# A change to a kernel

A Trainium2 kernel in raw Bass. Each change is traced through the code before it is run; then its result is given, and at the end why.

## The inputs

From the reference program:

~~~python
D_MODEL = 1024
BATCH = 1
SEQ = 512
DEPTH = 2
HEAD_DIM = 64
N_MEM = 256
MEM_HEADS = 4
CROSS_WIDTH = MEM_HEADS * HEAD_DIM
MIX_WIDTH = 12 * HEAD_DIM
ATTN_WIDTH = MIX_WIDTH + CROSS_WIDTH
EPS = 1e-6
NEG = -1e30
MLA_HEADS = 12
MLA_Q_RANK = 384
MLA_KV_RANK = 256
MLA_NOPE = 64
MLA_ROPE = 32
MLA_V = 64
MLA_QK = MLA_NOPE + MLA_ROPE
ROPE_THETA = 10000.0
Q_BLOCK = 128
MLA_IN = MLA_Q_RANK + MLA_KV_RANK + MLA_ROPE + CROSS_WIDTH
SWA_Q_HEADS = 12
SWA_KV_HEADS = 4
SWA_GROUP = SWA_Q_HEADS // SWA_KV_HEADS
WINDOW = 128
SWA_IN = (SWA_Q_HEADS + 2 * SWA_KV_HEADS) * HEAD_DIM + CROSS_WIDTH
D_FF = 4 * D_MODEL
N_MLA_LAYERS = (DEPTH + 1) // 2
N_SWA_LAYERS = DEPTH // 2
DEPTH_2 = 1
CONV_WIDTH_A = D_MODEL // 2
CONV_K = 3
N_HEADS = 8
N_KV_GROUPS = 2
HEADS_PER_GROUP = N_HEADS // N_KV_GROUPS
ATTN_WIDTH_2 = N_HEADS * HEAD_DIM
KV_WIDTH = N_KV_GROUPS * HEAD_DIM
CMP_BLOCK = 32
CMP_STRIDE = 16
SEL_BLOCK = 64
N_SEL = 16
WINDOW_2 = 512
N_NSA_BRANCH = 3
D_FF_2 = 2816
def setup_inputs(seed=0):
    out = dict(first_inputs(seed))
    for name, value in second_inputs(seed + 1).items():
        if name != "x":
            out[name + "_2"] = value
    return out
def setup_inputs(seed=0):
    import zlib
    import numpy as np
    out = dict(_drawn_inputs(seed))
    spreads = {}
    factors = {'attn_norm_g': 5.722,
     'mem_norm_g': 8.0,
     'mla_q_norm_g': 8.0,
     'mla_kv_norm_g': 8.0,
     'swa_sinks': 21.64,
     'norm1_g_2': 3.039,
     'q_norm_g_2': 31.841,
     'k_norm_g_2': 32.543,
     'cmp_k_pe_2': 23.021,
     'cmp_v_pe_2': 31.632,
     'norm2_g_2': 14.154,
     'ffn_conv_b_2': 20.921}
    for name, (base, spread) in spreads.items():
        noise = np.random.default_rng([zlib.crc32(name.encode()), seed]).standard_normal(out[name].shape)
        drawn = base * np.exp(spread * noise) if base else spread * noise
        out[name] = __import__('jax').numpy.asarray(drawn.astype(out[name].dtype))
    for name, factor in factors.items():
        out[name] = (out[name] * factor).astype(out[name].dtype)
    return out
~~~

## The kernel

This version passes the check below. Parts that the changes do not touch are left out, as marked.

~~~python
import math
from contextlib import ExitStack
import numpy as np
import concourse.bass as bass
from concourse import mybir
F32 = mybir.dt.float32
F32R = mybir.dt.float32r
I32 = mybir.dt.int32
ALU = mybir.AluOpType
ACT = mybir.ActivationFunctionType
AXX = mybir.AxisListType.X
P = 128
S = 512
NT = S // P
D = 1024
KD = D // P
# ... lines 17 to 19 left out
HD = 64
NH = 12
# ... lines 22 to 31 left out
NCH = 4
# ... lines 33 to 45 left out
SCALE = HD ** -0.5
# ... lines 47 to 57 left out
GAIN, NGAIN = columns([
    ("attn0", KD), ("attn1", KD), ("mlp0", KD), ("mlp1", KD), ("mem", KD), ("final", KD), ("c_kv", KKV),
    ("c_q", KQ), ("norm1", KD), ("norm2", KD), ("q", 1), ("k_cmp", 1), ("k_sel", 1), ("k_win", 1),
    ("conv_a", 3 * 4), ("ffn_conv", 3 * FF2), ("ffn_b", FF2), ("sinks", NH), ("pe_k", 16), ("pe_v", 16)])
class Plan:
    def __init__(self):
        self.steps, self.tile0, self.out0 = {}, {}, {}
# ... lines 65 to 67 left out
        self.steps[name] = [(self.tiles + t, c, w, k, self.outs + o) for t, c, w, k, o in steps]
# ... lines 69 to 73 left out
        for i, (t, _, _, _, o) in enumerate(every):
# ... lines 75 to 79 left out
        self.out_mark = {o: count[i] for o, i in last_out.items()}
        self.out_tile = {o: every[i][0] for o, i in last_out.items()}
        at = 0
        for name, steps in self.steps.items():
# ... lines 84 to 98 left out
    mem = []
# ... lines 100 to 107 left out
    mlp = []
# ... lines 109 to 126 left out
SPLIT_AT, NSPLIT = columns([("in0", 2), ("mem", 4), ("in1", 10), ("in2", 6)])
NORMS = [("in0", KD), ("mem", KD), ("c_kv", KKV), ("c_q", KQ), ("mlp0", KD), ("in1", KD), ("mlp1", KD),
         ("final", KD), ("norm1", KD), ("norm2", KD)]
# ... lines 130 to 135 stand in the diff
    step = fn(1) - fn(0)
    assert all(fn(j) == fn(0) + j * step for j in range(n - 1))
    return i * step + fn(0) if step else fn(0)
class Order:
    def __init__(self, eng, sem):
        self.eng, self.sem, self.n, self.more = eng, sem, 0, 0
    def step(self, ins):
        ins.then_inc(self.sem, 1)
        self.n += 1
    def wait(self):
        self.eng.wait_ge(self.sem, self.more + self.n)
    def then(self, ins):
        self.step(ins)
        self.wait()
# ... lines 150 to 161 left out
def program(nc, stream, gains, consts, x, mem, pos_rows, pos_cols, cmp_w1, cmp_w2, out):
    plan = PLAN
    ctx = ExitStack()
    with ctx:
        def tensor(stack, name, shape, dt=F32):
            row = 4 * math.prod(shape[1:])
            return stack.enter_context(nc.sbuf_tensor(name, shape, dt, align_bytes=32 if row % 2048 else 2048))
        X = tensor(ctx, "X", [P, KD, S])
        XH = tensor(ctx, "XH", [P, KD, S], F32R)
        XL = tensor(ctx, "XL", [P, KD, S], F32R)
        RAW = tensor(ctx, "RAW", [P, RING, TW])
        WH = tensor(ctx, "WH", [P, RING, TW], F32R)
        WL = tensor(ctx, "WL", [P, RING, TW], F32R)
        ACC = tensor(ctx, "ACC", [P, S])
# ... lines 176 to 181 stand in the diff
        SM = tensor(ctx, "SM", [P, 54])
        POSI = tensor(ctx, "POSI", [P, 2, NT], I32)
        VAR, STD, RCOL, POSQ = SM[:, 0:4], SM[:, 4:8], SM[:, 8:12], SM[:, 12:16]
        LEAST, SUM, RS = SM[:, 16:24], SM[:, 24:32], SM[:, 32:40]
        SINK, CB = SM[:, 40:52], SM[:, 52:54]
        BANK = [ctx.enter_context(nc.psum_tensor(f"bank{i}", [P, S], F32)) for i in range(8)]
        with ExitStack() as block1:
            KMH = tensor(block1, "KMH", [P, 2, MH, NMEM], F32R)
            KML = tensor(block1, "KML", [P, 2, MH, NMEM], F32R)
            KMV = tensor(block1, "KMV", [P, 2, NMEM])
            VM = tensor(block1, "VM", [P, 2, 2, MH * HD])
            PROB1 = tensor(block1, "PROB1", [P, 4, S])
            PT1 = tensor(block1, "PT1", [P, 2, S])
# ... lines 195 to 202 stand in the diff
                with ExitStack() as early:
# ... lines 204 to 211 left out
            with ExitStack() as mlp:
                HH = tensor(mlp, "HH", [P, CH, S], F32R)
                HL = tensor(mlp, "HL", [P, CH, S], F32R)
# ... lines 215 to 220 stand in the diff
                K1L = tensor(swa, "K1L", [P, NKV, S], F32R)
                V1 = tensor(swa, "V1", [P, NT, NKV * HD])
# ... lines 223 to 229 stand in the diff
            with ExitStack() as before:
# ... lines 231 to 240 stand in the diff
                    KNL = tensor(q_k_v, "KNL", [P, 2, NG, S], F32R)
                    VN = tensor(q_k_v, "VN", [P, NT, 2 * P])
                    VC = tensor(q_k_v, "VC", [P, 4, P])
                    PROB2 = tensor(q_k_v, "PROB2", [P, 2, S])
# ... lines 245 to 247 left out
                    PEW = tensor(q_k_v, "PEW", [P, 2, HD])
                    UP = tensor(q_k_v, "UP", [P, S + 2])
                    KC = tensor(q_k_v, "KC", [HD, 64])
                    KCT = tensor(q_k_v, "KCT", [HD, 2, 64])
                    KCH = tensor(q_k_v, "KCH", [P, NG, 32], F32R)
                    KCL = tensor(q_k_v, "KCL", [P, NG, 32], F32R)
                    CS = tensor(q_k_v, "CS", [P, 3, 32])
# ... lines 255 to 269 left out
        def signal(name):
            if name not in signals:
                signals[name] = ctx.enter_context(nc.semaphore(name))
            return signals[name]
        raw_in = [signal(f"raw_in{j}") for j in range(RING)]
        hi_done, lo_done = signal("hi_done"), signal("lo_done")
        products_done = signal("products_done")
        drained = signal("drained")
        consts_in, mem_in = signal("consts_in"), signal("mem_in")
        x_in = [signal(f"x_in{j}") for j in range(RING)]
        squared, added = signal("squared"), signal("added")
        sums_done, std_done = signal("sums_done"), signal("std_done")
        diag_done, scale_done = signal("diag_done"), signal("scale_done")
        scale_used = signal("scale_used")
        def const(name, a=0, n=1):
            return CT[:, CONST[name] + a:CONST[name] + a + n]
        def gain(name, j=0):
            if name == "final_norm1":
                return GF[:, j:j + 1]
            return GV[:, GAIN[name] + j:GAIN[name] + j + 1]
        IDENT, ONES, TRI = const("ident", 0, P), const("ones", 0, P), const("tri", 0, S)
        def blk(t, n=1):
            return slice(t * P, (t + n) * P)
# ... lines 293 to 339 left out
                    for j in range(t.shape[1] if len(t.shape) == 3 else 1)]
# ... lines 341 to 346 stand in the diff
            for u in units:
# ... lines 348 to 359 left out
        for o in list(range(CHANNELS + 12)) + [LAST_V]:
# ... lines 361 to 367 stand in the diff
            def load(n, slot, source):
# ... lines 369 to 371 left out
            for j in range(RING):
                sp.dma_start(X[:, 2 * j:2 * j + 2, :], x[:, 2 * j:2 * j + 2, :]).then_inc(x_in[j], 16)
# ... lines 374 to 425 left out
        def _(pe):
            def product(dst, lhs, rhs, start, stop):
# ... lines 428 to 434 stand in the diff
                o0 = first[0][4] if o0 is None else o0
                for j, (t, c, w, k, o, mark, start, stop) in enumerate(first):
                    if start and o >= RING:
                        pe.wait_ge(drained, over(lambda n: steps_of(n)[j][4] - RING + 1, i, dense.n))
                    if ready and (r := ready(o - o0, k, i)) is not None and r[2] not in seen:
                        seen.add(r[2])
                        pe.wait_ge(r[0], r[1])
                    if t not in tiles_seen:
                        tiles_seen.add(t)
                        pe.wait_ge(lo_done, over(lambda n: steps_of(n)[j][0] + 1, i, dense.n))
                    weights = WH[:, t % RING, c:c + w], WL[:, t % RING, c:c + w]
                    bank = BANK[o % RING]
                    if o - o0 in token_major:
                        tok = token_major[o - o0]
                        ins = product(bank[:, 0:w], [a[:, blk(tok)] for a in act(o - o0, k)], weights, start, stop)
                    else:
# ... lines 451 to 476 stand in the diff
                units, prob, pt = ATTENTION[name]
                for sem, value in ready:
                    pe.wait_ge(sem, value)
                rotated = name == "mla"
                n, ns, nt = len(units), len(SCORES), len(TURNED)
                for i in range(n + VALUE_LAG):
                    if i < n:
                        u = units[i]
                        if i >= ns:
# ... lines 486 to 491 stand in the diff
                        ins.then_inc(signal(name + "_scores"), 1)
# ... lines 493 to 520 left out
            def heads_ready(name):
                return lambda o, k, i: (signal(name + "_lo"), 2 * k + 2, k)
# ... lines 523 to 563 left out
                def step():
                    pe.wait_ge(signal("q0_copied"), h + 1)
                    if h >= 2:
                        pe.wait_ge(signal("q0_rotated_read"), h - 1)
                    else:
                        pe.wait_ge(signal("key_placed"), 16)
                    pe.matmul(BANK[6 + h % 2][0:QK, :], const("rot96", 0, QK)[0:QK, :], TMP[0:QK, h % 2, :],
                              start=True, stop=True).then_inc(signal("q0_rotated"), 1)
                return step
            dense(lambda _: plan.steps["up0"], 0,
                  lambda o, k: (XH[:, k if o < 14 else KKV + k, :], XL[:, k if o < 14 else KKV + k, :]),
                  token_major={6 + b: b for b in range(8)} | {10 + b: b for b in range(4)},
                  ready=lambda o, k, i: (signal("c_lo"), (k if o < 14 else KKV + k) + 1, (k, o < 14)),
# ... lines 577 to 590 stand in the diff
                first = 32 * (j % 3)
                pe.matmul(BANK[6 - j // 3][first:first + 32, :], const("head_rows", 0, 32), ACC[:], start=True,
# ... lines 593 to 606 left out
            def compress(step):
# ... lines 608 to 626 left out
                else:
# ... lines 628 to 635 stand in the diff
                for b in range(NT):
                    ins = pe.transpose(BANK[4][:, 24 * b:24 * b + 24], GATE_ROWS[:, blk(b)], IDENT[0:24, 0:24])
                ins.then_inc(signal("gate_turned"), 1)
            def cmp_scores(_):
                pe.wait_ge(signal("kc_done"), 1)
                pe.wait_ge(signal("split_lo"), SPLIT_AT["in2"] + 6)
# ... lines 642 to 689 left out
        def _(act):
# ... lines 691 to 699 left out
            def keep_ahead(o, tiles=AHEAD):
                while ahead[0] <= min(plan.out_tile[o] + tiles, plan.tiles - 1):
                    n = ahead[0]
                    hi_part(lambda c: n, 0)
                    ahead[0] += 1
# ... lines 705 to 709 left out
            def split_q(ready, src, dst):
                act.wait_ge(*ready)
                for half in range(2):
                    rows = slice(HD * half, HD * half + HD)
                    ins = act.activation(dst[rows, half, :], src[rows, :], ACT.Copy)
                ins.then_inc(signal("split_hi"), 1)
            def split_k(ready, src, dst):
                act.wait_ge(*ready)
                for half in range(2):
                    for to in range(2):
                        ins = act.activation(dst[HD * to:HD * to + HD, half, :], src[HD * half:HD * half + HD, :],
# ... lines 721 to 728 stand in the diff
            def std(norm, tokens=S):
                act.wait_ge(signal("var_done"), NORM_NO[norm] + 1)
                act.activation(STD[:, 0:tokens // P], VAR[:, 0:tokens // P], ACT.Sqrt).then_inc(std_done, 1)
# ... lines 732 to 741 stand in the diff
                        act.wait_ge(signal(name + "_turned"), j + 1)
                        if j >= len(pt):
                            act.wait_ge(signal(name + "_values"), j - len(pt) + 1)
                        act.activation(pt[j % len(pt)][:, 0:u.nk], BANK[TURNED[j % len(TURNED)]][:, 0:u.nk],
                                       ACT.Copy).then_inc(signal(name + "_pt"), 1)
                    if i < n:
                        u = units[i]
                        row, c = prob[i % len(prob)][:, u.terms], i % 8
                        act.wait_ge(signal(name + "_biased"), i + 1)
                        act.activation(row, row, ACT.Exp, scale=-1.0, bias=LEAST[:, c:c + 1],
                                       accum_out=SUM[:, c:c + 1]).then_inc(signal(name + "_exp"), 1)
                    j = i - VALUE_LAG - 1
                    if j >= 0 and units[j].head_end:
                        u = units[j]
                        act.wait_ge(signal(name + "_values"), j + 1)
                        act.activation(u.head_end[0], BANK[HEAD_OUT[u.head % 2]][u.out_rows, :], ACT.Copy
                                       ).then_inc(signal(name + "_hi"), 1)
            def output_projection(stage, norm, x_stage, own_operand=False, meanwhile=None):
                o0 = plan.out0[stage]
                for m in range(KD):
                    keep_ahead(o0 + m)
# ... lines 763 to 778 stand in the diff
                    for m in range(CH + 1):
                        if m < CH:
                            out_of = lambda c: o0 + 16 * c + m
                            keep(m)
                            act.wait_ge(products_done, over(lambda c: plan.out_mark[out_of(c)], i))
# ... lines 784 to 788 left out
                        if m >= 1:
                            act.wait_ge(drained, over(lambda c: o0 + 16 * c + m, i))
                            act.activation(HH[:, m - 1, :], AB[:, (m - 1) % 2, :], ACT.Copy
# ... lines 792 to 804 stand in the diff
                        keep_ahead_in_loop(o0 + 16 + m, i, 1, 16, NCH)
# ... lines 806 to 890 left out
            def split_keys_of_layer_1():
                for j in range(2):
                    split_k((drained, memo + 4 + j + 1), KMV[:, j, :], KMH[:, 1, 2 * j:2 * j + 2, :])
            output_projection("wo0", "mlp0", "mlp0", meanwhile=split_keys_of_layer_1)
            mlp("mlp0", "in1", "attn1", "in1")
            act.dma_start(POSB1[:], pos_rows[0]).then_inc(signal("pos1_in"), 16)
# ... lines 897 to 924 stand in the diff
                if j:
                    act.wait_ge(signal("head_sums"), j)
                else:
                    act.wait_ge(scale_done, NORM_NO["norm1"] + 1)
                act.activation(ACC[:], R32[:, j, :], ACT.Square).then_inc(signal("head_squares"), 1)
# ... lines 930 to 939 stand in the diff
# ... lines 940 to 983 left out
            def ffn_body(i, keep, first=False):
                for j in range(2):
# ... lines 986 to 994 left out
                    dst = H2H[:, 2 * i + j, :] if isinstance(i, int) else \
# ... lines 996 to 1001 left out
            for m in range(KD):
                keep_ahead(plan.out0["ffn_down"] + m)
        @block.vector
# ... lines 1005 to 1024 stand in the diff
                else:
                    dve.tensor_scalar(VAR[:, 0:nt], BANK[4][:, 0:nt], 1.0 / width, EPS, ALU.mult, ALU.add
                                      ).then_inc(signal("var_done"), 1)
                dve.wait_ge(std_done, n + 1)
                if of_normed:
                    own.then(dve.reciprocal(STD[:, 0:nt], STD[:, 0:nt]))
                    own.then(dve.tensor_tensor(RCOL[:, 0:nt], RCOL[:, 0:nt], STD[:, 0:nt], ALU.mult))
                else:
                    own.then(dve.reciprocal(RCOL[:, 0:nt], STD[:, 0:nt]))
                for t in range(nt):
                    ins = dve.tensor_scalar(diagonal[:, blk(t)], IDENT, RCOL[:, t:t + 1], factor, ALU.mult, ALU.mult)
# ... lines 1036 to 1045 stand in the diff
                dve.scalar_tensor_tensor(XL[:, m, :], X[:, m, :], gain(norm_gain, m), XH[:, m, :].bitcast(F32),
                                         ALU.mult, ALU.subtract).then_inc(signal(stage + "_x_lo"), 1)
            def output(o):
                dve.wait_ge(products_done, plan.out_mark[o])
                return BANK[o % RING]
            def both_halves(o, dst, j, by=None, factor=1.0):
                bank = output(o)
                for half in range(2):
# ... lines 1054 to 1056 left out
                    else:
                        ins = dve.scalar_tensor_tensor(dst[:, 2 * j + half, :], bank[rows, :], factor, by[rows, :],
# ... lines 1059 to 1062 left out
            def split_value(o, n, dst, by=None, factor=1.0):
                bank = output(o)
                if n >= 4:
                    dve.wait_ge(signal("split_lo"), n - 3)
                if by is None:
                    ins = dve.tensor_copy(dst, bank[:, 0:dst.shape[-1]])
                else:
                    ins = dve.scalar_tensor_tensor(dst, bank[:], factor, by[:], ALU.mult, ALU.mult)
                ins.then_inc(drained, 1)
            def split_lo_q(n, src, dst):
                dve.wait_ge(signal("split_hi"), n + 1)
                own.step(dve.tensor_tensor(dst[HD:P, 0, :], src[0:HD, :], dst[0:HD, 0, :].bitcast(F32), ALU.subtract))
                dve.tensor_tensor(dst[0:HD, 1, :], src[HD:P, :], dst[HD:P, 1, :].bitcast(F32), ALU.subtract
                                  ).then_inc(signal("split_lo"), 1)
            def split_lo_k(n, src, hi, lo):
                dve.wait_ge(signal("split_hi"), n + 1)
                for half in range(2):
                    rows = slice(HD * half, HD * half + HD)
                    for to in range(2):
                        ins = dve.tensor_tensor(lo[HD * to:HD * to + HD, half, :], src[rows, :],
# ... lines 1083 to 1086 left out
            def angles(pos, posf, inv, angle, turns, cos, sin, done, parts=(0, 1)):
                c1 = TWO_PI_PARTS
                if 0 in parts:
                    own.then(dve.tensor_copy(posf, pos))
                    own.then(dve.tensor_scalar(angle, posf, inv, None, ALU.mult))
                for dst, quarter in [((cos, 0.25), (sin, 0.0))[part] for part in parts]:
                    own.then(dve.tensor_scalar(turns, angle, 1.0 / (2 * np.pi), quarter, ALU.mult, ALU.add))
                    own.then(dve.tensor_scalar(turns, turns, MAGIC, -MAGIC, ALU.add, ALU.add))
                    own.then(dve.scalar_tensor_tensor(dst, turns, -c1[0], angle, ALU.mult, ALU.add))
                    own.then(dve.scalar_tensor_tensor(dst, turns, -c1[1], dst, ALU.mult, ALU.add))
# ... lines 1097 to 1106 stand in the diff
                        dve.wait_ge(signal(name + "_scores"), i + 1)
# ... lines 1108 to 1130 left out
                                          ).then_inc(signal(name + "_lo"), 1)
# ... lines 1132 to 1152 stand in the diff
                    static = isinstance(i, int)
# ... lines 1154 to 1169 left out
                    for m in range(KD + 1):
                        if m < KD:
                            out_of = lambda c: o0 + 16 * c + 8 + m
                            dve.wait_ge(products_done, over(lambda c: plan.out_mark[out_of(c)], i))
# ... lines 1174 to 1177 left out
                            dve.wait_ge(drained, over(lambda c: out_of(c) + 1, i))
# ... lines 1179 to 1190 stand in the diff
            for m in range(KD):
# ... lines 1192 to 1216 left out
                    dve.scalar_tensor_tensor(TMP[:, m % 2, 0:NMEM], MEM[:, m, :], gain("mem", m), ACC[:, 0:NMEM],
                                             ALU.mult, ALU.mult).then_inc(signal("mem_scaled"), 1)
# ... lines 1219 to 1309 left out
            s1 = SPLIT_AT["in1"]
# ... lines 1311 to 1314 left out
                                  ).then_inc(drained, 1)
# ... lines 1316 to 1322 stand in the diff
                own.step(dve.tensor_scalar(DIST[:, b, lo_:2 * P], POSF1[:, k0:k0 + 2 * P - lo_], -1.0,
                                           POSQ[:, b:b + 1], ALU.mult, ALU.add))
            own.wait()
            for b in range(NT):
                lo_ = P if b == 0 else 0
                ins = dve.tensor_tensor(DIST[:, b, lo_:2 * P], DIST[:, b, lo_:2 * P], const("band", lo_, 2 * P - lo_),
                                        ALU.add)
                if b < NT - 1:
                    own.step(ins)
# ... lines 1332 to 1372 stand in the diff
                    for b in range(NT):
# ... lines 1374 to 1376 left out
                bank = output(in2 + o)
                if o in (6, 7):
                    for g in range(NG):
                        rows = slice(HD * g, HD * g + HD)
                        own.step(dve.tensor_tensor(KCS[0:HD, o - 6, g, :], bank[rows, :], RBC[rows, :], ALU.mult))
                        ins = dve.tensor_tensor(KCS[HD:P, o - 6, g, 0:S - 1], bank[rows, 1:S], RBC[rows, 1:S], ALU.mult)
# ... lines 1383 to 1500 left out
            for what, j in IN2:
                if what not in ("sum", "split", "cmp_turn"):
# ... lines 1503 to 1516 stand in the diff
            for m in range(KD):
                if m:
                    dve.wait_ge(signal("mix_lo"), m)
                for g in range(2):
                    dve.tensor_tensor(TMP[:, g, :], output(mo + 4 * m + g)[:], RBC[:], ALU.mult).then_inc(drained, 1)
                for g in range(2):
                    bank = output(mo + 4 * m + 2 + g)
                    dve.wait_ge(signal("merge_gate"), 2 * m + g + 1)
                    dve.tensor_tensor(TMP[:, g, :], TMP[:, g, :], bank[:], ALU.mult).then_inc(drained, 1)
                dve.wait_ge(drained, mo + 4 * m + 4)
                dve.tensor_tensor(TMP[:, 0, :], TMP[:, 0, :], TMP[:, 1, :], ALU.add).then_inc(signal("mix_done"), 1)
# ... lines 1528 to 1533 stand in the diff
            def ffn_body(i, first=False):
# ... lines 1535 to 1573 left out
def units(w, n_k, width=P):
# ... lines 1575 to 1577 left out
    n, _, width = blocks.shape
# ... lines 1579 to 1698 left out
~~~

## The check

Each version is built for the chip and then run in the instruction-level simulator with its race detector on. The run must end, and the outputs must be finite and agree with the reference within bounds. A version can fail by a data race, a semaphore race, a deadlock, NaN or inf, wrong values, a read of memory that it has not written, or a refusal by the build. The simulator fills memory that was never written with NaN and refuses most reads of bytes that still belong to an earlier tile. The race detector takes semaphore waits and drains, with what follows from them, as order. Queue order serves between TensorE's matmuls and transposes, except in the row-tile case below; on another engine it does not order a compute instruction's write after an earlier compute instruction's read, whatever the distance. It also counts as data races, when nothing orders them, two engines on one PSUM bank and 32-partition quadrant, reads included; two matmuls from different row tiles of one tiling mode into one bank and quadrant; and two Pool instructions in which different Q7 cores both read or both write the same 16 partitions, the cores being counted from each operand's start partition. A wait on an engine's compute instruction covers its earlier compute instructions. Most reads of SBUF or PSUM bytes last written under another tensor's name are refused, padding included.

## Change 1, to the kernel above

~~~diff
--- before.py
+++ after.py
@@ -130,6 +130,12 @@
 NORM_NO = {name: i for i, (name, _) in enumerate(NORMS)}
 SQUARES0 = {name: sum(k for _, k in NORMS[:i]) for i, (name, _) in enumerate(NORMS)}
 NORM_K = dict(NORMS)
+def square_no(norm, m):
+    if norm in ("final", "norm1"):
+        return SQUARES0["final"] + 2 * m + (norm == "norm1")
+    return SQUARES0[norm] + m
+def squares_end(norm):
+    return SQUARES0["norm1"] + KD if norm == "final" else SQUARES0[norm] + NORM_K[norm]
 def over(fn, i, n=NCH):
     if isinstance(i, int):
         return fn(i)
@@ -176,6 +182,8 @@
         SQ = tensor(ctx, "SQ", [P, S])
         TMP = tensor(ctx, "TMP", [P, 2, S])
         RBC = tensor(ctx, "RBC", [P, S])
+        COS0 = COS2 = tensor(ctx, "COS", [P, S])
+        SIN0 = SIN2 = tensor(ctx, "SIN", [P, S])
         CT = tensor(ctx, "CT", [P, NCONST])
         GV = tensor(ctx, "GV", [P, NGAIN])
         GF = tensor(ctx, "GF", [P, KD])
@@ -195,8 +203,6 @@
             QX = tensor(block1, "QX", [P, MH, S], F32R)
             with ExitStack() as mla:
                 V0 = tensor(mla, "V0", [P, NT, NH * HD])
-                COS0 = tensor(mla, "COS0", [P, S])
-                SIN0 = tensor(mla, "SIN0", [P, S])
                 with ExitStack() as late:
                     QT0 = tensor(late, "QT0", [QK, NH, S])
                     KT0 = tensor(late, "KT0", [QK, NH, S])
@@ -215,6 +221,9 @@
                 RB2 = tensor(mlp, "RB2", [P, S])
                 AB = tensor(mlp, "AB", [P, 2, S])
                 DT = tensor(mlp, "DT", [P, 2, S])
+                POSB2 = tensor(mlp, "POSB2", [P, S], I32)
+                POSF2 = tensor(mlp, "POSF2", [P, S])
+                ANG2 = tensor(mlp, "ANG2", [P, 2, S])
             with ExitStack() as swa:
                 Q1 = tensor(swa, "Q1", [P, NH, S], F32R)
                 K1H = tensor(swa, "K1H", [P, NKV, S], F32R)
@@ -223,7 +232,7 @@
                 DIST = tensor(swa, "DIST", [P, NT, 2 * P])
                 BIAS = tensor(swa, "BIAS", [P, 2, NT, 2 * P + 1])
                 POSB1 = tensor(swa, "POSB1", [P, S], I32)
-                POSF1 = tensor(swa, "POSF1", [P, S])
+                POSF1 = POSB1[:].bitcast(F32)
         with ExitStack() as block2:
             YAH = tensor(block2, "YAH", [P, 4, S], F32R)
             YAL = tensor(block2, "YAL", [P, 4, S], F32R)
@@ -231,10 +240,8 @@
                 R32 = tensor(before, "R32", [P, 6, S])
                 KCS = tensor(before, "KCS", [P, 2, NG, S])
                 W1 = tensor(before, "W1", [P, 2, 16, HD])
-                COS2 = tensor(before, "COS2", [P, S])
-                SIN2 = tensor(before, "SIN2", [P, S])
+                FINAL = tensor(before, "FINAL", [P, S])
                 HR = tensor(before, "HR", [P, 2, S])
-                POSF2, POSB2 = HR[:, 0, :], HR[:, 1, :].bitcast(I32)
                 with ExitStack() as q_k_v:
                     QN = tensor(q_k_v, "QN", [P, NH2, S], F32R)
                     KNH = tensor(q_k_v, "KNH", [P, 2, NG, S], F32R)
@@ -341,6 +348,7 @@
         ATTENTION = {"mla": (mla_units(), ring(PROB1, ACC, SQ), ring(PT1, TMP[:, 0:1, :])),
                      "swa": (swa_units(), ring(PROB1, ACC, SQ), ring(PT1, TMP[:, 0:1, :])),
                      "nsa": (nsa_units(), ring(PROBW, ACC, SQ, TMP[:, 1:2, :]), ring(PT2, TMP[:, 0:1, :]))}
+        QX1 = [KMV[:].rearrange("p a n -> p (a n)"), POSF1]
         SCORES, TURNED, HEAD_OUT = (0, 1, 2), (3, 4, 7), (5, 6)
         for units, _, _ in ATTENTION.values():
             h = 0
@@ -361,7 +369,11 @@
             IN2.append(("out", o))
             IN2 += AFTER_OUT.get(o, [])
         def squares_of(norm, m):
+            if norm == "norm1":
+                return TMP[:, 0, :]
             return TMP[:, 1, :] if norm in ("in0", "mem") and m % 2 else SQ
+        def squares_sum(norm):
+            return TMP[:, 1, :] if norm == "norm1" else ACC
         block = ctx.enter_context(nc.Block())
         @block.sync
         def _(sp):
@@ -428,7 +440,7 @@
                 pe.matmul(dst, lhs[0], rhs[0], start=start, stop=False)
                 pe.matmul(dst, lhs[0], rhs[1], start=False, stop=False)
                 return pe.matmul(dst, lhs[1], rhs[0], start=False, stop=stop)
-            def dense(steps_of, i, act, n_tok=S, token_major=(), ready=None, after=None, seen=None, o0=None):
+            def dense(steps_of, i, act, n_tok=S, token_major=(), ready=None, after=None, seen=None, o0=None, released=None):
                 seen = set() if seen is None else seen
                 tiles_seen = set()
                 first = steps_of(0 if not isinstance(i, int) else i)
@@ -451,26 +463,29 @@
                         ins = product(bank[0:w, 0:n_tok], weights, act(o - o0, k), start, stop)
                     if mark:
                         ins.then_inc(products_done, 1)
+                    elif released and o - o0 == KD - 1:
+                        ins.then_inc(released, 1)
                     if stop and after and o - o0 in after:
                         for step in after[o - o0]:
                             step()
             dense.n = NCH
             def operand(hi, lo, first=0):
                 return lambda o, k: (hi[:, first + k, :], lo[:, first + k, :])
-            def sums(norm, tokens=S):
+            def sums(norm, tokens=S, column=0):
                 def step():
-                    pe.wait_ge(added, SQUARES0[norm] + NORM_K[norm])
+                    pe.wait_ge(added, squares_end(norm))
                     for t in range(tokens // P):
-                        ins = pe.matmul(BANK[4][:, t:t + 1], ACC[:, blk(t)], ONES[:, 0:1], start=True, stop=True)
+                        ins = pe.matmul(BANK[4][:, column + t:column + t + 1], squares_sum(norm)[:, blk(t)], ONES[:, 0:1],
+                                        start=True, stop=True)
                     ins.then_inc(sums_done, 1)
                 return step
-            def scales(norm, tokens=S, diagonal=ACC):
+            def scales(norm, tokens=S, diagonal=ACC, bank=5):
                 def step():
                     n = NORM_NO[norm]
                     if n:
-                        pe.wait_ge(scale_used, n)
+                        pe.wait_ge(scale_used, n - (norm == "norm1"))
                     pe.wait_ge(diag_done, n + 1)
-                    pe.matmul(BANK[5][:, 0:tokens], ONES, diagonal[:, 0:tokens], start=True, stop=True
+                    pe.matmul(BANK[bank][:, 0:tokens], ONES, diagonal[:, 0:tokens], start=True, stop=True
                               ).then_inc(scale_done, 1)
                 return step
             def attention(name, *ready):
@@ -486,6 +501,8 @@
                             pe.wait_ge(signal(name + "_biased"), i - ns + 1)
                         if rotated and i < NH * NT and i % NT == 0:
                             pe.wait_ge(signal("q0_done"), u.head + 1)
+                        if name == "swa" and i == NH * NT:
+                            pe.wait_ge(signal("split_lo"), SPLIT_AT["in2"])
                         for n_pass, (q, k) in enumerate(u.passes):
                             ins = pe.matmul(BANK[SCORES[i % ns]][:, u.keys], q, k, start=n_pass == 0,
                                             stop=n_pass == len(u.passes) - 1)
@@ -577,14 +594,16 @@
                   after={14 + h + 1: [rotate_query(h)] for h in range(NH - 1)})
             rotate_query(NH - 1)()
             attention("mla", (drained, plan.out0["wo0"]), (signal("split_lo"), SPLIT_AT["mem"] + 2))
-            dense(lambda _: plan.steps["wo0"], 0, operand(XH, XL), ready=heads_ready("mla"))
+            dense(lambda _: plan.steps["wo0"], 0, operand(XH, XL), ready=heads_ready("mla"),
+                  released=signal("wo0_operand_read"))
             mlp("mlp0")
             dense(lambda _: plan.steps["in1"], 0, operand(XH, XL), token_major={2 + b: b for b in range(NT)},
                   ready=lambda o, k, i: (signal("in1_x_lo"), k + 1, k),
                   after={0: [sums("in1")], 1: [scales("in1")]})
             attention("swa", (drained, plan.out0["wo1"]), (signal("column_zeroed"), len(SCORES)),
-                      (signal("split_lo"), SPLIT_AT["in2"]))
-            dense(lambda _: plan.steps["wo1"], 0, operand(XH, XL), ready=heads_ready("swa"))
+                      (signal("split_lo"), SPLIT_AT["in2"] - 2))
+            dense(lambda _: plan.steps["wo1"], 0, operand(XH, XL), ready=heads_ready("swa"),
+                  released=signal("wo1_operand_read"))
             mlp("mlp1")
             def head_sum(j):
                 pe.wait_ge(signal("head_squares"), j + 1)
@@ -628,8 +647,8 @@
                     pe.wait_ge(signal("cmp_squares"), 1)
                     pe.matmul(BANK[4][0:HD, 128:128 + 2 * NCMP], ONES[0:HD, 0:HD], KCT[:, 1, 0:2 * NCMP],
                               start=True, stop=True).then_inc(signal("cmp_sums"), 1)
-            after = {0: [sums("final")], 1: [scales("final", diagonal=TMP[:, 0, :])],
-                     2: [sums("norm1")], 3: [scales("norm1")]}
+            after = {0: [sums("final"), sums("norm1", column=NT)],
+                     1: [scales("final", diagonal=TMP[:, 0, :]), scales("norm1", bank=6)]}
             def turn_gates(_):
                 pe.wait_ge(signal("gate_sigmoid"), 1)
                 pe.wait_ge(signal("kc_done"), 1)
@@ -721,8 +740,8 @@
                                              ACT.Copy)
                 ins.then_inc(signal("split_hi"), 1)
             def square(norm, m, src, tokens=S, scale=1.0):
-                g = SQUARES0[norm] + m
-                behind = 1 if norm in ("in0", "mem") else 0
+                g = square_no(norm, m)
+                behind = 1 if norm in ("in0", "mem", "norm1") or norm == "final" and m else 0
                 if g > behind:
                     act.wait_ge(added, g - behind)
                 act.activation(squares_of(norm, m)[:, 0:tokens], src, ACT.Square, scale=scale).then_inc(squared, 1)
@@ -732,10 +751,12 @@
             def x_hi(stage, norm_gain, m):
                 act.activation(XH[:, m, :], X[:, m, :], ACT.Copy, scale=gain(norm_gain, m)
                                ).then_inc(signal(stage + "_x_hi"), 1)
-            def attention(name):
+            def attention(name, meanwhile={}):
                 units, prob, pt = ATTENTION[name]
                 n = len(units)
                 for i in range(n + VALUE_LAG + 1):
+                    if i in meanwhile:
+                        meanwhile[i]()
                     j = i - TURN_LAG
                     if 0 <= j < n:
                         u = units[j]
@@ -763,16 +784,13 @@
                     if m == 0 and meanwhile:
                         meanwhile()
                     if m == KD - 1 and not own_operand:
-                        act.wait_ge(products_done, plan.out_mark[o0 + KD - 1])
-                        for j in range(KD // 2):
+                        for j in range(KD - 1):
+                            act.wait_ge(signal(stage + "_operand_read"), j + 1)
                             x_hi(x_stage, norm, j)
                     act.wait_ge(drained, o0 + m + 1)
+                    if own_operand or m == KD - 1:
+                        x_hi(x_stage, norm, m)
                     square(norm, m, X[:, m, :])
-                    if own_operand:
-                        x_hi(x_stage, norm, m)
-                if not own_operand:
-                    for m in range(KD // 2, KD):
-                        x_hi(x_stage, norm, m)
             def mlp(name, norm_after, gain_after, stage_after):
                 o0, t0 = plan.out0[name], plan.tile0[name]
                 def up(i, keep):
@@ -792,13 +810,18 @@
                                            ).then_inc(signal(name + "_h_hi"), 1)
                 def chunk(i):
                     up(i, lambda m: keep_ahead(o0 + 16 * i + m))
+                    if i == NCH - 1 and norm_after == "final":
+                        act.wait_ge(signal("angles2"), 2)
+                        act.activation(COS2[:], COS2[:], ACT.Sin).then_inc(signal("sines2"), 1)
+                        act.activation(SIN2[:], SIN2[:], ACT.Sin).then_inc(signal("sines2"), 1)
                     for m in range(KD):
                         keep_ahead(o0 + 16 * i + 8 + m)
                         if i == NCH - 1:
                             act.wait_ge(signal(name + "_x_added"), KD * (NCH - 1) + m + 1)
+                            x_hi(stage_after, gain_after, m)
                             square(norm_after, m, X[:, m, :])
-                            if stage_after:
-                                x_hi(stage_after, gain_after, m)
+                            if norm_after == "final":
+                                square("norm1", m, X[:, m, :], scale=gain("final", m))
                 chunk(0)
                 with act.Fori(1, NCH - 1) as i:
                     def keep(m):
@@ -897,28 +920,24 @@
             in1 = plan.out0["in1"]
             keep_ahead(in1)
             std("in1")
-            for o in range(15):
-                if o < 14:
-                    keep_ahead(in1 + o)
+            for o in range(14):
+                keep_ahead(in1 + o)
                 if 1 <= o < 3:
                     split_k((drained, in1 + o), PROB1[:, o - 1, :], K1H[:, 2 * (o - 1):2 * o, :])
                 elif 7 <= o < 13:
                     split_q((drained, in1 + o), PROB1[:, (o - 5) % 4, :], Q1[:, 2 * (o - 7):2 * (o - 6), :])
-                elif 13 <= o:
-                    split_q((drained, in1 + o), PROB1[:, (o - 5) % 4, :], QX[:, 2 * (o - 13):2 * (o - 12), :])
-            attention("swa")
+            def memory_queries(j):
+                return lambda: split_q((drained, in1 + 13 + j), QX1[j], QX[:, 2 * j:2 * j + 2, :])
+            attention("swa", {3: memory_queries(0), 6: memory_queries(1)})
             output_projection("wo1", "mlp1", "mlp1")
             act.wait_ge(signal("gains_done"), 1)
+            act.dma_start(POSB2[:], pos_rows[1]).then_inc(signal("pos2_in"), 16)
             mlp("mlp1", "final", "final_norm1", "in2")
-            act.dma_start(POSB2, pos_rows[1]).then_inc(signal("pos2_in"), 16)
             act.dma_start(W1[:], cmp_w1).then_inc(signal("w_cmp_in"), 16)
             act.dma_start(W2[:], cmp_w2).then_inc(signal("w_cmp_in"), 16)
             in2 = plan.out0["in2"]
             keep_ahead(in2)
             std("final")
-            for m in range(KD):
-                square("norm1", m, X[:, m, :], scale=gain("final", m))
-            keep_ahead(in2 + 2)
             std("norm1")
             def head_square(j):
                 act.wait_ge(drained, in2 + j + 1)
@@ -930,10 +949,6 @@
             for what, j in IN2:
                 if what == "out":
                     keep_ahead(in2 + j)
-                    if j == 6:
-                        act.wait_ge(signal("angles2"), 2)
-                        act.activation(COS2[:], COS2[:], ACT.Sin).then_inc(signal("sines2"), 1)
-                        act.activation(SIN2[:], SIN2[:], ACT.Sin).then_inc(signal("sines2"), 1)
                     if j == CHANNELS + 3:
                         act.wait_ge(drained, in2 + GATES + 1)
                         act.activation(GATE_ROWS, GATE_ROWS, ACT.Sigmoid).then_inc(signal("gate_sigmoid"), 1)
@@ -1005,20 +1020,19 @@
         def _(dve):
             own = Order(dve, signal("dve_own"))
             def add_square(norm, m, tokens=S):
-                g = SQUARES0[norm] + m
-                sq = squares_of(norm, m)
+                g, sq, total = square_no(norm, m), squares_of(norm, m), squares_sum(norm)
                 dve.wait_ge(squared, g + 1)
                 if m == 0:
-                    ins = dve.tensor_copy(ACC[:, 0:tokens], sq[:, 0:tokens])
+                    ins = dve.tensor_copy(total[:, 0:tokens], sq[:, 0:tokens])
                 else:
                     dve.wait_ge(added, g)
-                    ins = dve.tensor_tensor(ACC[:, 0:tokens], ACC[:, 0:tokens], sq[:, 0:tokens], ALU.add)
+                    ins = dve.tensor_tensor(total[:, 0:tokens], total[:, 0:tokens], sq[:, 0:tokens], ALU.add)
                 ins.then_inc(added, 1)
-            def scale_columns(norm, width, tokens=S, factor=1.0, diagonal=ACC, of_normed=False):
+            def scale_columns(norm, width, tokens=S, factor=1.0, diagonal=ACC, of_normed=False, column=0):
                 n, nt = NORM_NO[norm], tokens // P
                 dve.wait_ge(sums_done, n + 1)
                 if of_normed:
-                    own.then(dve.tensor_scalar(VAR[:, 0:nt], BANK[4][:, 0:nt], 1.0 / width, None, ALU.mult))
+                    own.then(dve.tensor_scalar(VAR[:, 0:nt], BANK[4][:, column:column + nt], 1.0 / width, None, ALU.mult))
                     for _ in range(2):
                         own.then(dve.tensor_tensor(VAR[:, 0:nt], VAR[:, 0:nt], RCOL[:, 0:nt], ALU.mult))
                     dve.tensor_scalar(VAR[:, 0:nt], VAR[:, 0:nt], EPS, None, ALU.add).then_inc(signal("var_done"), 1)
@@ -1036,10 +1050,10 @@
                     if t < nt - 1:
                         own.step(ins)
                 ins.then_inc(diag_done, 1)
-            def scale_rows(norm, dst, tokens=S):
+            def scale_rows(norm, dst, tokens=S, bank=5):
                 n = NORM_NO[norm]
                 dve.wait_ge(scale_done, n + 1)
-                dve.tensor_copy(dst[:, 0:tokens], BANK[5][:, 0:tokens]).then_inc(scale_used, 1)
+                dve.tensor_copy(dst[:, 0:tokens], BANK[bank][:, 0:tokens]).then_inc(scale_used, 1)
                 dve.wait_ge(scale_used, n + 1)
             def x_lo(stage, norm_gain, m):
                 dve.wait_ge(signal(stage + "_x_hi"), m + 1)
@@ -1097,10 +1111,12 @@
                     own.then(dve.scalar_tensor_tensor(dst, turns, -c1[2], dst, ALU.mult, ALU.add))
                     own.then(dve.tensor_scalar(dst, dst, 2 * np.pi * quarter, PI_MAX, ALU.add, ALU.min))
                     dve.tensor_scalar(dst, dst, -PI_MAX, None, ALU.max).then_inc(signal(done), 1)
-            def attention(name):
+            def attention(name, meanwhile={}):
                 units, prob, pt = ATTENTION[name]
                 n = len(units)
                 for i in range(n + VALUE_LAG + 2):
+                    if i in meanwhile:
+                        meanwhile[i]()
                     if i < n:
                         u = units[i]
                         row = prob[i % len(prob)]
@@ -1132,21 +1148,17 @@
             def output_projection(stage, norm, x_stage, own_operand=False):
                 o0 = plan.out0[stage]
                 for m in range(KD + 1):
+                    if m == KD - 1 and not own_operand:
+                        for j in range(KD - 1):
+                            x_lo(x_stage, norm, j)
                     if m < KD:
                         bank = output(o0 + m)
                         dve.tensor_tensor(X[:, m, :], X[:, m, :], bank[:], ALU.add).then_inc(drained, 1)
-                    if m == KD and not own_operand:
-                        for j in range(KD // 2):
-                            x_lo(x_stage, norm, j)
                     if m >= 1:
-                        add_square(norm, m - 1)
-                        if own_operand:
+                        if own_operand or m == KD:
                             dve.wait_ge(drained, o0 + m)
                             x_lo(x_stage, norm, m - 1)
-                if not own_operand:
-                    dve.wait_ge(drained, o0 + KD)
-                    for m in range(KD // 2, KD):
-                        x_lo(x_stage, norm, m)
+                        add_square(norm, m - 1)
             def mlp(name, norm_after, gain_after, stage_after):
                 o0 = plan.out0[name]
                 def chunk(i):
@@ -1179,12 +1191,16 @@
                             dve.tensor_tensor(X[:, m, :], X[:, m, :], DT[:, m % 2, :], ALU.add
                                               ).then_inc(signal(name + "_x_added"), 1)
                         if static and i == NCH - 1 and m >= 1:
+                            x_lo(stage_after, gain_after, m - 1)
                             add_square(norm_after, m - 1)
-                            if stage_after:
-                                x_lo(stage_after, gain_after, m - 1)
+                            if norm_after == "final":
+                                add_square("norm1", m - 1)
                 chunk(0)
                 with dve.Fori(1, NCH - 1) as i:
                     chunk(i)
+                if norm_after == "final":
+                    dve.wait_ge(signal("pos2_in"), 16)
+                    angles(POSB2[:], POSF2[:], const("inv_nsa"), ANG2[:, 0, :], ANG2[:, 1, :], COS2[:], SIN2[:], "angles2")
                 chunk(NCH - 1)
             in0, memo = plan.out0["in0"], plan.out0["mem"]
             dve.wait_ge(consts_in, 32)
@@ -1316,7 +1332,7 @@
             dve.wait_ge(signal("pos1_in"), 16)
             own.step(dve.tensor_copy(POSQ, POSI[:, 0, :]))
             own.step(dve.tensor_scalar(SINK, GV[:, GAIN["sinks"]:GAIN["sinks"] + NH], -1.0, None, ALU.mult))
-            own.then(dve.tensor_copy(POSF1[:], POSB1[:]))
+            own.then(dve.tensor_copy(POSF1, POSB1[:]))
             own.step(dve.memset(DIST[:, 0, 0:P], 0.0))
             for b in range(NT):
                 lo_, k0 = (P, 0) if b == 0 else (0, (b - 1) * P)
@@ -1332,41 +1348,40 @@
             ins.then_inc(signal("dist_done"), 1)
             for m in range(2):
                 split_lo_k(s1 + m, PROB1[:, m, :], K1H[:, 2 * m:2 * m + 2, :], K1L[:, 2 * m:2 * m + 2, :])
-            for m in range(9):
-                if m < 8:
-                    split_value(in1 + 6 + m, s1 + 2 + m, PROB1[:, (2 + m) % 4, :], RBC, -SCALE)
-                if m >= 1:
-                    dst = Q1[:, 2 * m - 2:2 * m, :] if m <= 6 else QX[:, 2 * m - 14:2 * m - 12, :]
-                    split_lo_q(s1 + 1 + m, PROB1[:, (1 + m) % 4, :], dst)
+            for m in range(8):
+                split_value(in1 + 6 + m, s1 + 2 + m, PROB1[:, (2 + m) % 4, :] if m < 6 else QX1[m - 6], RBC, -SCALE)
+                if 1 <= m < 7:
+                    split_lo_q(s1 + 1 + m, PROB1[:, (1 + m) % 4, :], Q1[:, 2 * m - 2:2 * m, :])
             dve.wait_ge(drained, in1 + 14)
             for b in SCORES:
                 dve.memset(BANK[b][:, 2 * P:2 * P + 1], 0.0).then_inc(signal("column_zeroed"), 1)
             dve.wait_ge(signal("column_zeroed"), len(SCORES))
-            attention("swa")
+            def memory_queries(j):
+                return lambda: split_lo_q(s1 + 8 + j, QX1[j], QX[:, 2 * j:2 * j + 2, :])
+            attention("swa", {6: memory_queries(0), 9: memory_queries(1)})
             output_projection("wo1", "mlp1", "mlp1")
             dve.tensor_tensor(GF[:], GV[:, GAIN["final"]:GAIN["final"] + KD], GV[:, GAIN["norm1"]:GAIN["norm1"] + KD],
                               ALU.mult).then_inc(signal("gains_done"), 1)
             dve.wait_ge(signal("gains_done"), 1)
             mlp("mlp1", "final", "final_norm1", "in2")
             scale_columns("final", D, diagonal=TMP[:, 0, :])
-            for m in range(KD):
-                add_square("norm1", m)
-            scale_rows("final", TMP[:, 1, :])
-            scale_columns("norm1", D, of_normed=True)
-            dve.wait_ge(signal("w_cmp_in"), 32)
-            for x_, name in enumerate(("pe_k", "pe_v")):
-                weighted = PROB2[:].rearrange("p a (j h) -> p (a j) h", h=HD)
-                embedding = GV[:, GAIN[name]:GAIN[name] + 16].unsqueeze(2).to_broadcast([P, 16, HD])
-                own.then(dve.tensor_tensor(weighted, W1[:, x_, :, :], embedding, ALU.mult))
-                dve.tensor_reduce(PEW[:, x_, :], weighted.rearrange("p j h -> p h j"), AXX, ALU.add
-                                  ).then_inc(signal("positions_weighted"), 1)
-                dve.wait_ge(signal("positions_weighted"), x_ + 1)
-            scale_rows("norm1", RBC)
-            own.step(dve.memset(UP[:, 0:2], 0.0))
-            own.step(dve.memset(VC[:], 0.0))
-            own.step(dve.memset(KCH[:].bitcast(F32), 0.0))
-            own.step(dve.memset(KCL[:].bitcast(F32), 0.0))
-            own.step(dve.tensor_scalar(gain("q"), gain("q"), -SCALE, None, ALU.mult))
+            scale_columns("norm1", D, of_normed=True, column=NT)
+            scale_rows("final", FINAL)
+            scale_rows("norm1", RBC, bank=6)
+            def prepare_compression():
+                dve.wait_ge(signal("w_cmp_in"), 32)
+                for x_, name in enumerate(("pe_k", "pe_v")):
+                    weighted = PROB2[:].rearrange("p a (j h) -> p (a j) h", h=HD)
+                    embedding = GV[:, GAIN[name]:GAIN[name] + 16].unsqueeze(2).to_broadcast([P, 16, HD])
+                    own.then(dve.tensor_tensor(weighted, W1[:, x_, :, :], embedding, ALU.mult))
+                    dve.tensor_reduce(PEW[:, x_, :], weighted.rearrange("p j h -> p h j"), AXX, ALU.add
+                                      ).then_inc(signal("positions_weighted"), 1)
+                    dve.wait_ge(signal("positions_weighted"), x_ + 1)
+                own.step(dve.memset(UP[:, 0:2], 0.0))
+                own.step(dve.memset(VC[:], 0.0))
+                own.step(dve.memset(KCH[:].bitcast(F32), 0.0))
+                own.step(dve.memset(KCL[:].bitcast(F32), 0.0))
+                own.then(dve.tensor_scalar(gain("q"), gain("q"), -SCALE, None, ALU.mult))
             in2 = plan.out0["in2"]
             def in2_out(o):
                 if o == LAST_V:
@@ -1503,14 +1518,8 @@
                     {"out": in2_out, "scale": head_scale, "spread": head_norm, "rotate": head_rotated,
                      "compress": compress, "gates": gates, "split_lo": head_split_lo, "cmp_scores": cmp_softmax}[what](j)
                 if what == "out" and j == 3:
-                    for m in range(KD):
-                        dve.scalar_tensor_tensor(X[:, m, :], X[:, m, :], gain("final", m), TMP[:, 1, :],
-                                                 ALU.mult, ALU.mult).then_inc(signal("x_normed"), 1)
-                    dve.wait_ge(signal("pos2_in"), 16)
-                    angles(POSB2, POSF2, const("inv_nsa"), PROB2[:, 0, :], PROB2[:, 1, :], COS2[:], SIN2[:],
-                           "angles2")
+                    prepare_compression()
             dve.wait_ge(signal("gate_done"), NT)
-            dve.wait_ge(signal("x_normed"), KD)
             dve.wait_ge(signal("ya_done"), 4)
             attention("nsa")
             mo = plan.out0["merge"]
@@ -1528,6 +1537,9 @@
                 dve.wait_ge(signal("mix_hi"), m + 1)
                 dve.tensor_tensor(MIXL[:, m, :], TMP[:, 0, :], MIXH[:, m, :].bitcast(F32), ALU.subtract
                                   ).then_inc(signal("mix_lo"), 1)
+                dve.scalar_tensor_tensor(X[:, m, :], X[:, m, :], gain("final", m), FINAL[:], ALU.mult, ALU.mult
+                                         ).then_inc(signal("x_normed"), 1)
+            dve.wait_ge(signal("x_normed"), KD)
             output_projection("wo2", "norm2", "norm2", own_operand=True)
             fo = plan.out0["ffn_up"]
             own.step(dve.memset(GB[:, :, 0:2], 0.0))
~~~

### Trace

**1. Hunks, in order.**
- `square_no`, `squares_end`: numbering of `squared`/`added` for "final" and "norm1".
- `COS0 = COS2`, `SIN0 = SIN2` become whole-program tensors. The `mla` and `before` copies go.
- `POSB2`, `POSF2`, `ANG2` enter the `mlp` stack. `POSF1` becomes a view of `POSB1`, and `FINAL` is added.
- `QX1` views `KMV` and `POSF1`. norm1 squares go to `TMP[:, 0]` and their sum to `TMP[:, 1]`.
- `dense` gains `released`. `sums` gains `column`, `scales` gains `bank`.
- PE swa attention gets a later `split_lo` wait. wo0/wo1 signal `_operand_read`.
- `after` in in2: both sums after output 0 (BANK[4]), both scales after output 1 (BANK[5], BANK[6]).
- ACT: the `square` wait, `meanwhile`, the x_hi order, early sines and norm1 squares in the last chunk of mlp1.
- DVE: matching orders, `scale_columns(column=)`, `scale_rows(bank=)`, `prepare_compression`, deferred memory-query split, `X` normed in the merge loop.

**2. Square numbering.** Let B = `SQUARES0["final"]`. final m is B+2m and norm1 m is B+2m+1, so m=0 gives B and B+1, m=3 gives B+6 and B+7, m=7 gives B+14 and B+15. `squares_end` is B+16 for both, since `SQUARES0["norm1"]` = B+8. norm2 still starts at B+16. Counts agree.

Is `SQ` overwritten before it is added? final m≥1 waits `added >= B+2m-1`, which includes final m-1 (index B+2m-2). norm1 m waits `added >= B+2m`, which includes norm1 m-1. final 0 waits for B, so all mlp1 squares are added. Closed.

**3. Last-chunk circular wait?** ACT, per m: wait `x_added`, x_hi(m), square final, square norm1. DVE trip m adds X[m], then x_lo(m-1), both adds (m-1). At m=1 ACT waits for `added` B+1 and B+2; DVE supplies them in trip 1 after x_hi(0) and squares 0, which ACT issued earlier. At m=7 ACT needs B+13 and B+14 from DVE trip 7. DVE trip 8 needs only ACT trip 7. No cycle.

**4. Output projection.** ACT at m=7 waits `_operand_read >= 1..7`, then rewrites XH[0..6]. DVE does x_lo(0..6) before `output(o0+7)`. X[6] is complete because ACT passed `drained >= o0+7` at m=6, and DVE's x_lo waits on x_hi. PE's output 7 does not depend on either. With eight k steps and only the last marked, the `elif` gives seven increments, enough for `j + 1 = 7`. Whether an inner step of output 7 is also marked, for a tile's end, lies in omitted lines 69 to 79. No fault is shown.

**5. Deferred memory queries.** DVE writes `QX1[0]` and `QX1[1]` at outputs 12 and 13. ACT splits them at i=3 and i=6, DVE at i=6 and i=9. ACT's i=3 needs `drained` at in1 + 13, which DVE gives before attention, and early biased units, which DVE issues before its own i=6 wait. PE waits for the full `split_lo` at i=48, and DVE supplies it by i=9, so the count is reached. `KMV` viewed flat has 2*256 = 512 elements, matching S. `POSF1` was read into `DIST`, followed by `own.wait()`, before the new write. No printed fault.

**6. Position and angle buffers.** `POSB2` overlays swa storage only after that stage: ACT issues its DMA after the wo1 `drained` waits. DVE waits `pos2_in >= 16` before reading. `angles` signals `angles2` twice before DVE chunk 3; ACT waits for 2 after its up part of that chunk. DVE is not waiting for the sines there. Closed.

**7. BANK[4] in in2.** After output 0, PE executes two steps back to back:
`after = {0: [sums("final"), sums("norm1", column=NT)], ...`
`sums("final")` waits `added >= B+16`, writes BANK[4][:, 0:4] by four matmuls, and the last increments `sums_done` to `NORM_NO["final"] + 1` = 8. `sums("norm1")` waits for the same B+16, already met, then writes BANK[4][:, 4:8] and raises `sums_done` to 9.

DVE runs `scale_columns("final", D, diagonal=TMP[:, 0, :])`. Its gate is `dve.wait_ge(sums_done, n + 1)` with n = 7, so 8 opens it. It then reads `BANK[4][:, 0:nt]`, columns 0:4, on all four quadrants.

Does anything keep PE's second group from this read? The only wait inside `sums` is on `added`; no `var_done` is involved. Does anything keep the DVE read until 9? No, the call for "final" waits for 8. So the norm1 matmuls and the DVE read are unordered. Disjoint columns do not help: the Trainium skill's PSUM page makes the conflict one of bank and 32-partition quadrant. The old `after` put `sums("norm1")` at output 2, behind `scales("final")`, which waits `diag_done >= 8`, and DVE produces that only after reading BANK[4]. That order is gone.

**8. Is the overlap real?** DVE's second call waits `sums_done >= 9`, which protects its read of columns 4:8, but the first read stands before it. PE's next DVE-dependent wait is `scales("final")` after output 1, behind the norm1 matmuls. No implied edge exists on any schedule.

**9. Remaining scale path.** BANK[5] takes the final row scale and BANK[6] the norm1 one. norm1 needs `scale_used >= 7`; a different bank makes that enough. Its diagonal in `ACC` is written after `sums_done >= 9`, so both sums have read `ACC` and `TMP[:, 1]`. The final diagonal in `TMP[:, 0]` follows all norm1 adds, through `added >= B+16` at PE. `scale_rows(..., bank=6)` precedes the DVE drains of in2, and head squares feeding `head_sum` need those drains. Closed.

**10. FINAL and X.** `FINAL` is written by `scale_rows("final", FINAL)` and waited through `scale_used`. X is normed in the merge loop, with `x_normed >= KD` before wo2 adds to it. Closed. SBUF growth cannot be totalled from the printed lines.

**11. Forecast.** The fault met first in the printed code is BANK[4]: PE's `sums("norm1", column=NT)` matmuls against DVE's read in `scale_columns("final")`, missing an edge on every schedule. The unseen tile marks of step 4 and the space total are lesser, open possibilities. The values themselves would come out right, so the race detector should be what reports the failure.

Verdict before the run: it fails with a data race (chance of passing: 4 in 100).

### Result

The version failed with a data race.

~~~text
PsumBankConflict: PSUM bank conflict (core 0): DVE READ(bank4) and the earlier PE WRITE(bank4) both use PSUM bank 4, partitions 0-31, and nothing orders them: the earlier instruction is PE instruction #5190 and engine DVE is only synchronized with PE instructions through #5186.
Prior Instruction I-6023 :  PE Matmult out=[dt.float32@bank4_set+7:[[512, 128], [1, 1]]] in=[dt.float32@CT_set+146:[[1586, 128], [1, 1]], dt.float32@TMP_set+896:[[1024, 128], [1, 128]]] start_tensor_calc=True stop_tensor_calc=True tile_size=(128, 128) tile_position=(0, 0)  update:S[sums_done]++1
Current Instruction I-14241 : DVE TensorScalarPtr wait:S[sums_done]>=8 out=[dt.float32@SM_set:[[54, 128], [1, 4]]] in=[dt.float32@bank4_set:[[512, 128], [1, 4]], 0.0009765625, 0.000001] op0=AluOpType.mult reverse0=False op1=AluOpType.add reverse1=False apply_transpose=False is_tensor_scalar_addr=False is_scalar_tensor_tensor=False is_tensor_tensor_scan=False negate_second_output=False  update:S[var_done]++1
~~~

## Trying a fix

Step 7 found this: PE #5190 writes `bank4_set+7` from `TMP_set+896`, the last norm1 sum; DVE's `sums_done>=8` reaches only #5186, the last final sum. The final read must wait for 9, which needs no further DVE work and keeps both sums after output 0.

~~~diff
--- before.py
+++ after.py
@@ -1031,5 +1031,5 @@
             def scale_columns(norm, width, tokens=S, factor=1.0, diagonal=ACC, of_normed=False, column=0):
                 n, nt = NORM_NO[norm], tokens // P
-                dve.wait_ge(sums_done, n + 1)
+                dve.wait_ge(sums_done, n + 1 + (norm == "final"))
                 if of_normed:
                     own.then(dve.tensor_scalar(VAR[:, 0:nt], BANK[4][:, column:column + nt], 1.0 / width, None, ALU.mult))
~~~

Count 9 comes from the last norm1 sum, so the final read of bank 4 follows both groups. PE reaches 9 with only `added`, already met, so no circular wait arises. The scales use banks 5 and 6 and keep their own waits. No space is added. The remaining risk is a second fault hidden behind this one: the late `prepare_compression`, or the life of `FINAL` up to the merge, both of which touch left-out lines. Chance of passing: 73 in 100.

The patched version passed the check.

The run confirms that `sums_done` at 9 orders the final read behind both groups, and that no second fault follows in this check; the patched version was not run on a chip. It cures the fault and keeps the change's order. It gives up the overlap of the final read with the norm1 matmuls. "The final read must wait for 9" is too strong. By the same rule, norm1's sums could go to another bank that is free at that point, or PE could wait for the final `var_done` before them. The `var_done` wait was not run.

## Why change 1 failed

The deciding rule, in the check's text, the message and the Trainium skill's PSUM page, is that two engines conflict per bank and 32-partition quadrant, whatever the columns.

In the passing kernel `sums("norm1")` came after output 2, behind `scales("final")`, whose `diag_done` wait follows the DVE read. A chip is exposed too: the PSUM page reports a collision error and wrong data for colliding reads.

The trace in hindsight. Step 7 decided it, with the right pair, bank and semaphore values; step 8 confirmed the missing edge.

One statement in step 8 is false: "PE's next DVE-dependent wait is `scales("final")` after output 1". Output 1 starts earlier with `pe.wait_ge(drained, ...)`, a semaphore that DVE increments. That wait is for `o - RING + 1`, which only covers outputs before in2 and does not order the bank 4 read, so the finding stands.

Step 11's "The values themselves would come out right" can hold only for the simulator: by the PSUM page, a read that collides on a chip mostly gets wrong data.

Step 4's inner marks rested on left-out lines, and step 10 left the SBUF total open. The patched version keeps both unchanged and passed, so they cause no failure in the build and simulator. The trace named no second fault, and the run showed none.

To carry over. When two reductions are issued back to back on TensorE and the reader's wait covers only the first, check that the second write and the first read differ in PSUM bank or 32-partition quadrant. Otherwise order them: the reader waits for the last reduction, or TensorE waits for the read before it issues the second. Separate columns of one bank and quadrant do not keep the two apart.
